# A change to a kernel

A Trainium2 kernel in raw Bass. Each change is traced through the code before it is run; then its result is given, and at the end why.

## The inputs

From the reference program:

~~~python
D_MODEL = 2048
BATCH = 1
SEQ = 256
DEPTH = 1
CHUNK = 64
D_MIX = D_MODEL
D_LRU = D_MIX // 2
D_POOL = D_MIX - D_LRU
LRU_HEADS = 16
LRU_HEAD_DIM = D_LRU // LRU_HEADS
CONV_WIDTH = 4
LRU_C = 8.0
POOL_WINDOWS = (2, 4, 8, 16)
POOL_GROUPS = len(POOL_WINDOWS)
POOL_GROUP_DIM = D_POOL // POOL_GROUPS
D_FF = ((8 * D_MODEL + 3 * 256 - 1) // (3 * 256)) * 256
N_MOD = 6
EPS = 1e-6
N_HEADS_MLA = 8
Q_LORA_RANK = 512
KV_LORA_RANK = 512
QK_NOPE_DIM = 128
QK_ROPE_DIM = 64
QK_HEAD_DIM = QK_NOPE_DIM + QK_ROPE_DIM
V_HEAD_DIM = 128
MLA_WIDTH = N_HEADS_MLA * V_HEAD_DIM
N_HEADS_SB = 8
SB_HEAD_DIM = 128
SB_WIDTH = N_HEADS_SB * SB_HEAD_DIM
D_FF_2 = -(-8 * D_MODEL // (3 * 256)) * 256
D_IN = Q_LORA_RANK + KV_LORA_RANK + QK_ROPE_DIM + 3 * SB_WIDTH + 2 * D_MODEL
Q_BLOCK = 128
ROPE_THETA = 10000.0
_drawn_inputs = setup_inputs
def setup_inputs(seed=0):
    out = dict(first_inputs(seed))
    for name, value in second_inputs(seed + 1).items():
        if name != "x":
            out[name + "_2"] = value
    return out
def setup_inputs(seed=0):
    import zlib
    import numpy as np
    out = dict(_drawn_inputs(seed))
    spreads = {}
    factors = {'g_norm_mix': 3.612,
     'b_conv': 4.468,
     'b_rg_a': 8.0,
     'b_rg_i': 8.0,
     'ls_pool': 2.705,
     'g_norm_ffn': 3.661,
     'g_norm1_2': 7.178,
     'g_norm2_2': 4.204,
     'g_q_latent_2': 8.0,
     'g_kv_latent_2': 8.0,
     'g_q_head_2': 8.0,
     'g_k_head_2': 8.0}
    for name, (base, spread) in spreads.items():
        noise = np.random.default_rng([zlib.crc32(name.encode()), seed]).standard_normal(out[name].shape)
        drawn = base * np.exp(spread * noise) if base else spread * noise
        out[name] = __import__('jax').numpy.asarray(drawn.astype(out[name].dtype))
    for name, factor in factors.items():
        out[name] = (out[name] * factor).astype(out[name].dtype)
    return out
~~~

## The kernel

This version passes the check below. Parts that the changes do not touch are left out, as marked.

~~~python
import numpy as np
from contextlib import ExitStack
import concourse.bass as bass
from concourse import mybir
F32 = mybir.dt.float32
F32R = mybir.dt.float32r
I32 = mybir.dt.int32
ALU = mybir.AluOpType
ACT = mybir.ActivationFunctionType
AX_X = mybir.AxisListType.X
T = 256
D = 2048
# ... lines 13 to 39 left out
A_LAT, B_LAT, C_LAT = A_WIN2 + 3, B_WIN2 + 3, C_FFN1 + 1 + 1
A_PROJ, B_PROJ, C_PROJ = A_LAT + 2, B_LAT + 2, C_LAT + 4
A_END, C_END = A_PROJ + 2 + 2 * ND, C_PROJ + 2 * ND
# ... lines 43 to 110 left out
        before = [n for n in range(max(s - 8, RING3[1][0]), s) if place_of(n) == place_of(s)]
# ... lines 112 to 118 left out
class Count:
# ... lines 120 to 123 left out
    def leave(self, turns):
        assert self.at - self.start == self.per, (self.at - self.start, self.per)
        self.at, self.per = self.start + self.per * turns, 0
    def value(self, more=0, times=1, over=1):
        n = (self.at + more) // over * times
        if not self.per:
            return n
        assert self.per % over == 0
        return self.turn * (self.per // over * times) + n
class Counts:
    def __init__(self):
        self.unit, self.sub = Count(), Count()
# ... lines 136 to 144 left out
    def leave(self, turns):
        for count in self.all.values():
            count.leave(turns)
# ... lines 148 to 154 left out
def build(nc, x, c_rows, positions, rows_src, weights, ada_w, base_const, att_const, rg_a, rg_i, w_pool, out):
    w_in, w_out, w_gate, w_up, w_down, w_in2, w_uq, w_ukv, w_pa, w_pb, w_out2, w_ffin2, w_ffout2 = weights
    with ExitStack() as ctx:
# ... lines 158 to 166 left out
        R = place("R", [P, 88, T])
# ... lines 168 to 204 left out
        rf = R[:, :, :].rearrange("p a b -> p (a b)")
# ... lines 206 to 208 left out
        tiles = lambda a, n: rf[:, a * T:(a + n) * T]
# ... lines 210 to 213 left out
        CRAW = R[0:32, 2, 0:P]
        PRAW = R[:, 0:2, :].rearrange("p a (b c) -> p (a b) c", c=P)
        CON = tiles(64, 7)
        CS = [tiles(71, 1), tiles(72, 1)]
        PS = [ctx.enter_context(nc.psum_tensor(f"PS{i}", [P, 2, 512], F32)) for i in range(4)]
        PAIR = dict(A=PS[0], B=PS[1], C=PS[2], D=PS[3])
        flat = lambda pair: PAIR[pair][:, :, :].rearrange("p a b -> p (a b)")
        four = lambda pair: flat(pair).rearrange("p (a b) -> p a b", a=4)
        SMALL, MISC = PS[3][:, 0, :], PS[3][:, 1, :]
# ... lines 223 to 226 left out
        KPE = tiles(87, 1)
# ... lines 228 to 236 left out
        POOLED = [YF[:, 12:16, :], R[:, 16:20, :]]
# ... lines 238 to 252 left out
        bank = lambda pair, n: PAIR[pair][:, n, :]
# ... lines 254 to 258 left out
        sem = lambda n: ctx.enter_context(nc.semaphore(n))
        raw_in = [sem(f"raw_in{i}") for i in range(4)]
        hi_done, lo_done, pe_sub = sem("hi_done"), sem("lo_done"), sem("pe_sub")
# ... lines 262 to 266 left out
        free = {p: sem(f"free_{p}") for p in "ABC"}
# ... lines 268 to 273 left out
        act_chain, dve_chain, pool_chain = sem("act_chain"), sem("dve_chain"), sem("pool_chain")
# ... lines 275 to 294 left out
        hd_sq, hd_ss, hd_ms, hd_rt, rope_in, rope_swap, hd_scaled = (
            sem(n) for n in ("hd_sq", "hd_ss", "hd_ms", "hd_rt", "rope_in", "rope_swap", "hd_scaled"))
# ... lines 297 to 304 left out
        def _(sp):
            c = Counts()
            def slot_free():
                last = 2 * (c.unit.at - 4)
                if any(first <= last < end for first, end in NATIVE):
                    sp.wait_ge(pe_sub, last + 2)
# ... lines 311 to 467 left out
        def _(pool):
            c = Counts()
            def ada(layer, col):
                for k in range(KT):
                    if layer == 0:
                        slot = ada_slot(c.ada.at)
                        if slot >= 8 and ada_uses(c.ada.at) == 0:
                            pool.wait_ge(pe_sub, 2 * U_WOUT1)
# ... lines 476 to 492 left out
            def step(ins):
                c.chain.at += 1
                ins.then_inc(pool_chain, 1)
                pool.wait_ge(pool_chain, c.chain.value())
# ... lines 497 to 534 left out
            pool.wait_ge(free["B"], B_PROJ + 2)
# ... lines 536 to 549 left out
        def _(act):
            c = Counts()
            def step(ins):
                c.chain.at += 1
                ins.then_inc(act_chain, 1)
                act.wait_ge(act_chain, c.chain.value())
            def hi(n=1):
                for _ in range(n):
# ... lines 558 to 561 left out
                    if c.sub.at >= 26:
                        act.wait_ge(pe_sub, c.sub.value(1 - deep))
# ... lines 564 to 567 left out
            def copy_out(pair, dst, func=ACT.Copy):
                act.wait_ge(pe_sub, c.sub.value(-2))
# ... lines 570 to 623 left out
            def affine(k, n, shift, pairs):
# ... lines 625 to 628 left out
                for t in range(4):
                    if n in (0, 2) and t == 2:
                        ins.then_inc(ft_two, 1)
                    ins = nc.scalar.activation(FT[n % 4][:, t, :], PAIR[pairs[q % 2]][:, tb, t * P:(t + 1) * P],
                                               ACT.Identity, scale=MC[:, 4 * q + t:4 * q + t + 1],
                                               bias=MOD[:, shift + 4 * q + t:shift + 4 * q + t + 1])
                ins.then_inc(ft_in, 1)
            def boundary(k, groups, shift, pairs):
                to_ft = lambda n: affine(k, n, shift, pairs)
# ... lines 638 to 672 left out
            def ffn(k, skip, final=False):
                def gate():
                    act.wait_ge(pe_sub, c.sub.value(-2))
# ... lines 676 to 686 left out
                def high(src, ready, value):
# ... lines 688 to 690 left out
                    if deep:
                        act.wait_ge(pe_sub, c.sub.value(1 - deep))
# ... lines 693 to 696 left out
                def by_sevens(skip, body):
# ... lines 698 to 700 left out
                    for turn in range(N_SEVEN):
                        first = SUB_SEVEN + PER_SEVEN * turn
                        for at in range(PER_SEVEN):
# ... lines 704 to 724 left out
                            if at == 16:
                                act.wait_ge(pe_sub, first + 12)
# ... lines 727 to 793 left out
            def conv_first_tap(t):
                nc.scalar.activation(R[:, 24 + t, :], R[:, t, :], ACT.Identity, scale=tap(3, t),
                                     bias=PRM[:, COL["b_conv"] + t:COL["b_conv"] + t + 1]).then_inc(conv_first, 1)
            def sigmoids(n):
                act.wait_ge(rg_mm, 4 * n + 4)
                name, kind = ("b_rg_a", "b_rg_i")[n // 2], n // 2
                for t in range(n % 2 * 4, n % 2 * 4 + 4):
                    nc.scalar.activation(R[:, 32 + 8 * kind + t, :], flat("C")[:, t % 4 * T:(t % 4 + 1) * T],
# ... lines 802 to 812 left out
            act.wait_ge(pe_sub, 20)
            nc.scalar.activation(tiles(0, 4), flat("A"), ACT.Copy).then_inc(free["A"], 1)
            hi(2)
            act.wait_ge(pe_sub, 22)
            nc.scalar.activation(tiles(4, 4), flat("B"), ACT.Copy).then_inc(free["B"], 1)
            act.wait_ge(pe_sub, 24)
# ... lines 819 to 822 left out
            for s in range(2, 24):
# ... lines 824 to 833 left out
                if s in (17, 18):
                    act.wait_ge(c8_done, 1)
                    act.wait_ge(rg_sig, 8)
                    for t in range(4 * (s - 17), 4 * (s - 17) + 4):
                        nc.scalar.activation(R[:, t, :], R[:, 32 + t, :], ACT.Exp, scale=SM[:, t:t + 1])\
# ... lines 839 to 843 left out
                if s in (21, 22):
                    act.wait_ge(a_done, 8)
                    for t in range(4 * (s - 21), 4 * (s - 21) + 4):
                        nc.scalar.activation(R[:, 32 + t, :], R[:, 32 + t, :], ACT.Tanh, scale=SM[:, t:t + 1])\
# ... lines 848 to 851 left out
            act.wait_ge(pe_sub, 48)
# ... lines 853 to 890 left out
            for s in range(16):
# ... lines 892 to 894 left out
                if s in (3, 5):
                    n = (s - 3) // 2
                    nc.scalar.activation(YF[:, 4 * n:4 * n + 4, :], R[:, 4 * n:4 * n + 4, :], ACT.Square)\
# ... lines 898 to 910 left out
            for hp in range(4):
                for s in range(16):
                    hi()
                    if s == 1 and hp == 0:
                        act.wait_ge(pe_sub, c.sub.value(-2))
                        nc.scalar.activation(KPE, PAIR["C"][:, 0, 0:T], ACT.Copy).then_inc(free["C"], 1)
# ... lines 917 to 925 left out
                    if s == 7 and hp == 1:
                        act.wait_ge(lat_ev, 1)
                        nc.scalar.activation(HQ[:, :, 0:T], R[:, 0:4, :], ACT.Copy).then_inc(h_hi, 1)
# ... lines 929 to 933 left out
                    if s == 13 and hp == 0:
                        act.wait_ge(ang_done, 2)
                        for n in range(2):
                            nc.scalar.activation(CS[n], tiles(74 + n, 1), ACT.Sin).then_inc(trig_done, 1)
                    if s == 15:
                        act.wait_ge(y_mm, hp + 1)
                        nc.scalar.activation(yf[:, (8 + 2 * hp) * T:(10 + 2 * hp) * T], PAIR["C"][:, 0, :], ACT.Copy)\
# ... lines 941 to 962 left out
            split([(lat_ev, 1)], src=R, first=1)
            for n in range(7):
# ... lines 965 to 972 left out
                if n == 3:
                    act.wait_ge(free["A"], A_LAT - 1)
                    act.wait_ge(free["C"], C_LAT)
                    nc.scalar.activation(tiles(77, 1), KPE, ACT.Square).then_inc(hd_sq, 1)
# ... lines 977 to 989 left out
            for hp in range(4):
                if hp in (0, 3):
                    hi()
                if hp == 0:
                    act.wait_ge(pe_sub, 2 * (U_LAT + 7))
# ... lines 995 to 1007 left out
                nc.scalar.activation(SC, PAIR["B"][:, :, 0:384], ACT.Copy).then_inc(pt_ev, 1)
# ... lines 1009 to 1031 left out
        def _(dve):
            c = Counts()
            def step(ins):
                c.chain.at += 1
                ins.then_inc(dve_chain, 1)
                dve.wait_ge(dve_chain, c.chain.value())
            def lo(n=1):
                for _ in range(n):
                    half, slot = (c.sub.at - (SUB_AFTER if c.sub.at >= SUB_SEVEN else 0)) % 2, c.unit.at % 4
                    j, _ = ring(c.sub.at)
                    dve.wait_ge(hi_done, c.sub.value(1) - native_before(c.sub.at))
                    nc.vector.tensor_tensor(WLO[j][:, :, :], RAW[slot][:, 2 * half:2 * half + 2, :],
                                            WHI[j][:, :, :].bitcast(F32), ALU.subtract).then_inc(lo_done, 1)
                    c.sub.at += 1
                    c.unit.at += half
# ... lines 1047 to 1069 left out
            def ada_end():
                dve.wait_ge(ada_red, c.ada_group.value(1))
                if c.ada_group.at < 4:
                    q = c.ada_group.at
                    quad = lambda t: t[:, 0:32].rearrange("p (w n) -> p w n", w=2)[:, :, 4 * q:4 * q + 4]
                    nc.vector.tensor_tensor(quad(MOD), SMALL[:, 0:8].rearrange("p (w n) -> p w n", w=2), quad(PRM), ALU.add)\
# ... lines 1076 to 1121 left out
            def gated(src, k, n):
                dve.wait_ge(gt_row, 16 * (k + 1))
                return nc.vector.tensor_tensor(TMP, src, row(GT_ROW, n), ALU.mult)
            def add_gated(k, n):
                nc.vector.tensor_tensor(chunk(X, n), TMP, chunk(X, n), ALU.add).then_inc(x_step, 1)
                dve.wait_ge(x_step, 4 * k + n + 1)
            def last_half(pair, k, tb, freed, end):
# ... lines 1129 to 1131 left out
                else:
                    dve.wait_ge(pe_sub, end)
                ins = nc.vector.tensor_tensor(TMP[:, tb, :], PAIR[pair][:, tb, :], GT_ROW[:, 1536:2048], ALU.mult)
# ... lines 1135 to 1180 left out
            def boundary(pair, k, freed, squares):
                end = c.sub.value()
                to_h = lambda n: h_piece(k, n)
                if k == 3:
                    lo()
                if k > 1:
                    last_half(pair, k - 1, 0, freed, end)
                if k == 2:
                    lo()
# ... lines 1190 to 1195 left out
                if k == 1:
                    lo()
# ... lines 1198 to 1201 left out
                lo()
# ... lines 1203 to 1207 left out
                lo()
                to_h(3)
                x_hat(k, 5)
                lo()
# ... lines 1212 to 1215 left out
                lo(2)
                to_h(6)
                to_h(7)
            def residual(pair, k, n, freed):
                dve.wait_ge(pe_sub, c.sub.value(-2))
                gated(PAIR[pair][:, :, :], k, n).then_inc(free[pair], 1)
                dve.wait_ge(free[pair], freed)
                add_gated(k, n)
            def win_body(layer=None, skip=0):
                for s in range(16):
                    if s >= skip:
                        lo()
                    if layer is not None:
                        ada_beside(layer, s, 16)
            def ffn(k, a_free, c_free, skip, layers):
                def product(back=2):
                    dve.wait_ge(pe_sub, c.sub.value(-back))
# ... lines 1233 to 1239 left out
                def add_down(n, back=2):
                    dve.wait_ge(pe_sub, c.sub.value(-back))
                    pair = "AC"[n % 2]
                    nc.vector.tensor_tensor(chunk(yt, n), PAIR[pair][:, :, :], chunk(yt, n), ALU.add)\
                        .then_inc(free[pair], 1)
                    return pair
                def fold(n):
                    step(gated(chunk(yt, n), k, n))
# ... lines 1248 to 1250 left out
                def last_gated(n):
                    dve.wait_ge(pe_sub, c.sub.value(-2))
                    pair = "AC"[n % 2]
                    gated(PAIR[pair][:, :, :], k, n).then_inc(free[pair], 1)
                def last_added(n):
                    dve.wait_ge(free["AC"[n % 2]], freed[n])
                    add_gated(k, n)
# ... lines 1258 to 1282 left out
                def by_sevens():
# ... lines 1284 to 1286 left out
                    for turn in range(N_SEVEN):
                        first = SUB_SEVEN + PER_SEVEN * turn
                        for at in range(PER_SEVEN):
# ... lines 1290 to 1307 left out
                            if at == 19:
                                dve.wait_ge(q1_copied, turn + 1)
                                dve.wait_ge(pe_sub, first + 16)
# ... lines 1311 to 1313 left out
                            if at == 20:
                                dve.wait_ge(pe_sub, first + 17)
# ... lines 1316 to 1320 left out
                            if at == GATE_END + 3:
                                dve.wait_ge(pe_sub, first + GATE_END)
# ... lines 1323 to 1325 left out
                            if at == UP_END + 3:
                                dve.wait_ge(pe_sub, first + UP_END)
# ... lines 1328 to 1340 left out
                def body(skip=0, subs=24, up=True, previous=True, layer=None, early=False):
                    for s in range(subs):
                        if s >= skip:
                            lo()
# ... lines 1345 to 1371 left out
                for s in range(16):
                    lo()
# ... lines 1374 to 1386 left out
                for s in range(16):
                    lo()
# ... lines 1389 to 1453 left out
            def convolution(t):
                dve.wait_ge(conv_first, t + 1)
                for n, j in enumerate((2, 1, 0)):
# ... lines 1457 to 1459 left out
                    nc.vector.scalar_tensor_tensor(R[:, 24 + t, s:T], R[:, t, 0:T - s], tap(j, t), R[:, 24 + t, s:T],
# ... lines 1461 to 1463 left out
            lo(2)
            for _ in range(4):
                ada_rest()
            for s in range(2, 24):
                lo()
                if s < 10:
                    convolution(s - 2)
                for _ in range(ADA_IN_W_IN[s]):
                    ada_rest()
            dve.wait_ge(a_done, 8)
            dve.wait_ge(rg_mm, 16)
            step(nc.vector.tensor_tensor(tiles(48, 8), tiles(0, 8), tiles(0, 8), ALU.mult))
            dve.wait_ge(tanh_done, 8)
            nc.vector.scalar_tensor_tensor(tiles(48, 8), tiles(48, 8), 1.0, tiles(32, 8), ALU.add, ALU.mult)\
                .then_inc(m2_done, 1)
            dve.wait_ge(rg_sig, 16)
            dve.wait_ge(conv_step, 24)
            step(nc.vector.tensor_tensor(tiles(40, 8), tiles(40, 8), tiles(24, 8), ALU.mult))
            for _ in range(8):
                ada_rest()
            dve.wait_ge(root_done, 1)
            step(nc.vector.tensor_tensor(tiles(40, 8), tiles(40, 8), tiles(32, 8), ALU.mult))
            for t in range(8):
                ins = nc.vector.tensor_tensor_scan(R[:, 24 + t, :], R[:, t, :], R[:, 40 + t, :], 0.0, ALU.mult, ALU.add)
            step(ins)
            dve.wait_ge(gelu_done, 1)
            dve.wait_ge(pooled_mm, 2)
            for q in range(2):
                nc.vector.tensor_tensor(YF[:, 4 * q:4 * q + 4, :], R[:, 24 + 4 * q:28 + 4 * q, :],
                                        R[:, 8 + 4 * q:12 + 4 * q, :], ALU.mult).then_inc(yf_quad, 1)
            def residual_of(n, last, freed):
                dve.wait_ge(pe_sub, 2 * U_WOUT1 + last + 1)
                pair = W_OUT1_PAIR[n]
                gated(PAIR[pair][:, :, :], 0, n).then_inc(free[pair], 1)
                dve.wait_ge(free[pair], freed)
                add_gated(0, n)
            for _ in range(24):
                ada_rest()
            residual_of(0, 15, 3)
            for _ in range(10):
                ada_rest()
            residual_of(1, 19, 4)
            for _ in range(8):
                ada_rest()
            residual_of(2, 23, 2)
            for _ in range(len(ADA_REST) - ADA_FIRST - 50):
                ada_rest()
            last_half("B", 0, 0, 4, 0)
            ada_end()
            c.unit.at, c.sub.at = U_FFN1, 2 * U_FFN1
            modulation(COL["g_norm_ffn"], mod_at(0, 4), 10)
            boundary("B", 1, 4, 8)
            ffn(1, A_FFN1, C_FFN1, 6, (0, 1))
            modulation(COL["g_norm1_2"], mod_at(1, 1), 16, COL["g_norm_final"])
            boundary("C", 2, C_FFN1, 16)
            for s in range(6, 16):
                lo()
                if 7 <= s < 15:
                    tb, q = divmod(s - 7, 4)
                    at = X[:, tb, q * 512:(q + 1) * 512]
                    step(nc.vector.scalar_tensor_tensor(at, at, RS[:, 2 * tb:2 * tb + 1], GF_ROW[:, q * 512:(q + 1) * 512],
                                                        ALU.mult, ALU.mult))
            win_body(1)
            win_body(1)
            for s in range(16):
                lo()
                ada_beside(1, s, 16)
                if s == 6:
                    dve.wait_ge(lat_sq, 2)
                    half = YF[:, 0:8, :].rearrange("p (n h t) c -> p n h (t c)", n=2, h=2)
                    step(nc.vector.tensor_tensor(half[:, :, 0, :], half[:, :, 0, :], half[:, :, 1, :], ALU.add))
                    nc.vector.tensor_tensor(YF[:, 0:5:4, :], YF[:, 0:5:4, :], YF[:, 1:6:4, :], ALU.add)\
                        .then_inc(lat_folded, 1)
                if s == 14:
                    dve.wait_ge(lat_rt, 1)
                if s in (14, 15):
                    n = s - 14
                    name = ("g_q_latent_2", "g_kv_latent_2")[n]
                    for t in range(4):
                        ins = nc.vector.scalar_tensor_tensor(R[:, 4 * n + t, :], R[:, 4 * n + t, :],
                                                             PRM[:, COL[name] + t:COL[name] + t + 1], YF[:, 8 + n, :],
                                                             ALU.mult, ALU.mult)
            ins.then_inc(lat_ev, 1)
            lo(2)
            whole, turns, ang = tiles(73, 1).bitcast(I32), tiles(76, 1), tiles(77, 1)
# ... lines 1549 to 1565 stand in the diff
                step(nc.vector.tensor_scalar(r, r, shift, 3.1415925, ALU.add, ALU.min))
                nc.vector.tensor_scalar(r, r, -3.1415925, None, ALU.max).then_inc(ang_done, 1)
            both = lambda at: CON[:, at:at + 384].rearrange("p (a b) -> p a b", a=1).to_broadcast([P, 2, 384])
            for hp in range(4):
                for s in range(16):
                    lo()
                    if s == 2:
                        dve.wait_ge(z_mm, hp + 1)
                        step(nc.vector.scalar_tensor_tensor(three(78), PAIR["C"][:, :, 0:384], 128 ** -0.5,
                                                            both(SB_ONE), ALU.mult, ALU.mult))
                        nc.vector.tensor_tensor(three(78), three(78), both(SB_NEG), ALU.add).then_inc(z_dve, 1)
                    if s == 6:
                        dve.wait_ge(z_act, hp + 1)
                        if hp:
                            dve.wait_ge(a_act, hp)
                        nc.vector.scalar_tensor_tensor(tiles(84, 3), tiles(78, 3), 0.0, tiles(81, 3), ALU.max, ALU.add)\
                            .then_inc(sp_done, 1)
                    if s == 9:
                        dve.wait_ge(u_mm, hp + 1)
                        nc.vector.tensor_tensor(three(84), three(78), PS[3][:, :, 0:384], ALU.subtract)\
                            .then_inc(w_dve, 1)
                    if s == 8 and hp == 1:
                        c.quad.at += 1
# ... lines 1589 to 1596 stand in the diff
            lo(2)
            def merge_b(g):
                dve.wait_ge(pe_sub, c.sub.value())
                nc.vector.tensor_tensor(tiles(48 + 4 * g, 4), flat("C"), tiles(48 + 4 * g, 4), ALU.mult)\
                    .then_inc(free["C"], 1)
            col = lambda name: PRM[:, COL[name]:COL[name] + 1]
            def rope_gains(hp):
                dve.wait_ge(hd_sq, 1 + 3 * (hp + 1))
                if hp == 0:
                    nc.vector.tensor_scalar(KPE, KPE, col("k_rope"), None, ALU.mult).then_inc(rope_in, 1)
                nc.vector.tensor_scalar(R[:, 16 + hp, :], R[:, 16 + hp, :], col("q_rope"), None, ALU.mult)\
                    .then_inc(rope_in, 1)
            def fold_squares(hp):
                dve.wait_ge(hd_sq, 1 + 3 * (hp + 1))
                for nope, rope, rows in ((78, 80, slice(0, 64)), (79, 80, slice(64, P)), (81, 77, slice(0, 64)),
                                         (82, 77, slice(64, P))):
                    ins = nc.vector.tensor_tensor(R[rows, nope, :], R[rows, rope, :], R[rows, nope, :], ALU.add)
                ins.then_inc(hd_folded, 1)
            def nope_scaled(hp):
                dve.wait_ge(hd_rt, hp + 1)
                for a in range(2):
                    nc.vector.scalar_tensor_tensor(R[:, 8 + 2 * hp + a, :], R[:, 8 + 2 * hp + a, :], col("g_q_head_2"),
# ... lines 1619 to 1632 stand in the diff
                    ins = nc.vector.tensor_tensor(R[h, KR(hp, a), :], R[h, 87, :], R[h, 75 + a, :], ALU.mult)
                ins.then_inc(hd_scaled, 1)
            split(1, src=R, first=1)
            for n in range(7):
                if n == 4:
                    rope_gains(0)
                    fold_squares(0)
                if n == 5:
# ... lines 1641 to 1646 stand in the diff
                    split(1, first=n + 1)
                if n == 3:
                    step(nc.vector.memset(tiles(28, 4), 0.0))
                if n == 5:
                    rope_scaled(0)
                    rope_gains(1)
            for hp in range(4):
                dve.wait_ge(s_mm, hp + 1)
                step(nc.vector.scalar_tensor_tensor(SC, PAIR["A"][:, :, 0:384], 192 ** -0.5, both(MLA_NEG), ALU.mult,
                                                    ALU.add))
                for a in range(2):
                    for qb, (k0, k1) in enumerate(((0, 128), (128, 384))):
                        n = 2 * a + qb
                        ins = nc.vector.tensor_reduce(SM[:, n:n + 1], SC[:, a, k0:k1], AX_X, ALU.max)
                step(ins)
                nc.vector.tensor_scalar(SM[:, 0:4], SM[:, 0:4], -1.0, None, ALU.mult).then_inc(s_dve, 1)
                if hp == 1:
                    rope_gains(3)
                if hp < 3:
                    nope_scaled(hp + 1)
                lo(2)
                dve.wait_ge(p_act, hp + 1)
                step(nc.vector.reciprocal(SM[:, 8:12], SM[:, 4:8]))
                for a in range(2):
                    for qb, (k0, k1) in enumerate(((0, 128), (128, 384))):
                        n = 8 + 2 * a + qb
                        ins = nc.vector.tensor_scalar(SC[:, a, k0:k1], SC[:, a, k0:k1], SM[:, n:n + 1], None, ALU.mult)
                ins.then_inc(p_dve, 1)
                if hp == 0:
                    rope_gains(2)
                if hp < 2:
                    fold_squares(hp + 2)
                if hp < 3:
                    rope_scaled(hp + 1)
                merge_b(hp)
                lo(2)
                if hp == 2:
                    split(1, first=0)
            split(1, first=1)
            ga = lambda g: tiles(32 + 4 * g, 4)
            def merge_a_gated(n):
                dve.wait_ge(pe_sub, 2 * U_PROJ + 16 + 4 * (n + 1))
                c.chain.at += 1
                nc.vector.tensor_tensor(ga(MERGED[n]), flat("AB"[n % 2]), ga(MERGED[n]), ALU.mult).then_inc(dve_chain, 1)
            def merge_a_added(n):
                pair, g = "AB"[n % 2], MERGED[n]
                dve.wait_ge(dve_chain, c.chain.value())
                dve.wait_ge(free["C"], C_PROJ)
                nc.vector.tensor_tensor(chunk(yt, g), ga(g).rearrange("p (a b) -> p a b", a=2),
                                        tiles(48 + 4 * g, 4).rearrange("p (a b) -> p a b", a=2), ALU.add)\
                    .then_inc(free[pair], 1)
            for n in range(4):
                for t in range(4):
                    if n or t >= 2:
                        lo()
                    if t == 0 and n >= 2:
                        split_merged(n - 2)
                    if n and t == 1:
                        merge_a_gated(n - 1)
                    if n and t == 2:
                        merge_a_added(n - 1)
            lo()
# ... lines 1709 to 1716 stand in the diff
                        lo()
# ... lines 1718 to 1724 stand in the diff
            end = c.sub.value()
            for tb in range(2):
                last_half("C", 3, tb, C_END, end)
            assert c.unit.at == N_UNITS
        @block.tensor
        def _(pe):
            c = Counts()
            def mm(o, a, b, start, stop=False):
                return nc.tensor.matmul(o, a, b, start=start, stop=stop, skip_group_check=True)
            def low_ready(more=0):
                at = c.sub.at + more
                pe.wait_ge(lo_done, c.sub.value(more + 1) - native_before(at))
            def sub(pair, src, k0, first, last, kind="W", counted=True, middle=lambda: None):
                (j, _), used, o = ring(c.sub.at), c.all[pair], PAIR[pair]
                low_ready()
                if first and used.at:
                    pe.wait_ge(free[pair], used.value())
                for k in range(8 if kind == "K" else 0):
                    kk, n = k0 + k, slice(k % 4 * P, (k % 4 + 1) * P)
                    mm(o[:, 0, 0:T], WHI[j][:, k // 4, n], src[:, kk, 0:T], first and k == 0)
                    mm(o[:, 0, 0:T], WHI[j][:, k // 4, n], src[:, kk, T:2 * T], False)
                    ins = mm(o[:, 0, 0:T], WLO[j][:, k // 4, n], src[:, kk, 0:T], False, last and k == 7)
                for k in range(0 if kind == "K" else 2):
                    kk, begin, end = k0 + k, first and k == 0, last and k == 1
                    if kind == "W":
                        for t in range(4):
                            dst, n = o[:, t // 2, (t % 2) * T:(t % 2 + 1) * T], slice(t * P, (t + 1) * P)
                            mm(dst, WHI[j][:, k, n], src[:, kk, 0:T], begin and t % 2 == 0)
                            mm(dst, WHI[j][:, k, n], src[:, kk, T:2 * T], False)
                            ins = mm(dst, WLO[j][:, k, n], src[:, kk, 0:T], False, end)
                    if kind == "T":
                        for tb in range(2):
                            hi_x = src[:, kk, tb * P:(tb + 1) * P]
                            lo_x = src[:, kk, T + tb * P:T + (tb + 1) * P]
                            mm(o[:, tb, :], hi_x, WHI[j][:, k, :], begin)
                            mm(o[:, tb, :], lo_x, WHI[j][:, k, :], False)
                            ins = mm(o[:, tb, :], hi_x, WLO[j][:, k, :], False, end)
                    if k == 0:
                        middle()
                ins.then_inc(pe_sub, 1)
                c.sub.at += 1
                used.at += last and counted
            def by_tokens(pair, src, k0, first, before=lambda tb: None, middle=lambda: None,
                          counted=True, second=lambda tb: None):
                used, o, js = c.all[pair], PAIR[pair], [ring(c.sub.at + i)[0] for i in range(2)]
                if first and used.at:
                    pe.wait_ge(free[pair], used.value())
                for tb in range(2):
                    before(tb)
                    for i in range(2):
                        if tb == 0:
                            if i == 1:
                                middle()
                            low_ready(i)
                        if i == 1:
                            second(tb)
                        for k in range(2):
                            kk = k0 + 2 * i + k
                            hi_x = src[:, kk, tb * P:(tb + 1) * P]
                            lo_x = src[:, kk, T + tb * P:T + (tb + 1) * P]
                            mm(o[:, tb, :], hi_x, WHI[js[i]][:, k, :], first and i + k == 0)
                            mm(o[:, tb, :], lo_x, WHI[js[i]][:, k, :], False)
                            ins = mm(o[:, tb, :], hi_x, WLO[js[i]][:, k, :], False, not first and i + k == 2)
                        if tb == 1:
                            ins.then_inc(pe_sub, 1)
                    if tb == 0 and not first:
                        ins.then_inc(pe_tb, 1)
                c.sub.at += 2
                used.at += counted and not first
            def group(pair, src=H, k0=0, units=4, kind="W", quads=None, ada_after=None, counted=True, then={},
                      order=range(4), turned=None, tail=False):
                begin = 0
                if turned is not None:
                    k, pairs = turned
                    base = 8 * (k - 1)
                    def before(tb):
                        if tb == 0:
                            pe.wait_ge(ada_bias, c.ada_group.value())
                            pe.wait_ge(row_ev, k)
                            pe.wait_ge(free[pairs[1]], c.all[pairs[1]].value())
# ... lines 1805 to 1834 left out
            def ada_sum(acc=ACC):
# ... lines 1836 to 1838 left out
                for j in range(8):
                    ins = mm(SMALL[:, j:j + 1], acc[:, j * P:(j + 1) * P], ones[:, 0:1], True, True)
# ... lines 1841 to 1861 left out
            def stay_warm(pair, n):
                for _ in range(n):
                    nc.tensor.transpose(PAIR[pair][:, 1, 0:P], ident, ident)
            def turn(k, n, pairs):
# ... lines 1866 to 1869 left out
                for t in range(4):
                    at = (4 * q + t) * P
                    ins = nc.tensor.transpose(PAIR[pairs[q % 2]][:, tb, t * P:(t + 1) * P], x_hat_of(k)[:, tb, at:at + P],
# ... lines 1873 to 1891 left out
            def native(pair, src, quad, first, last, kind, then={}):
                used, o = c.all[pair], PAIR[pair]
                for s in range(2):
# ... lines 1895 to 1907 left out
                    ins.then_inc(pe_sub, 1)
# ... lines 1909 to 1912 left out
            def native_by_tokens(pair, src, middle):
                w = [raw_of(c.sub.at + s) for s in range(2)]
                for tb in range(2):
                    for t0 in range(4):
                        ins = mm(PAIR[pair][:, tb, :], src[:, t0, tb * P:(tb + 1) * P], w[t0 // 2][:, t0 % 2, :], False,
                                 t0 == 3)
                        if tb and t0 % 2:
                            ins.then_inc(pe_sub, 1)
# ... lines 1921 to 1925 left out
            def ffn(k, beside, gate_at):
# ... lines 1927 to 1947 left out
                def piece(out_, high, low, first, last):
# ... lines 1949 to 1954 left out
                    ins.then_inc(pe_sub, 1)
# ... lines 1956 to 1962 left out
                def both_halves(one, two, at, first, last):
# ... lines 1964 to 1971 left out
                    ins.then_inc(pe_sub, 1)
# ... lines 1973 to 2085 left out
            def gates(n):
# ... lines 2087 to 2095 left out
                for t in range(n % 2 * 4, n % 2 * 4 + 4):
                    mm(flat("C")[:, t % 4 * T:(t % 4 + 1) * T], tiles(48 + 4 * kind, 4)[:, t * P:(t + 1) * P],
                       R[:, 24 + t, :], True, True).then_inc(rg_mm, 1)
# ... lines 2099 to 2157 left out
            def logits(hp):
# ... lines 2159 to 2163 left out
                for a, h in heads_of(hp):
                    q, k = R[:, 8 + h, :], R[:, 16 + h, :]
                    mm(PAIR["C"][:, a, 0:256], k[:, 0:P], q, True, True)
                    ins = mm(PAIR["C"][:, a, 256:384], k[:, P:T], q[:, P:T], True, True)
# ... lines 2168 to 2179 left out
            def weighted(hp):
                pe.wait_ge(a_act, hp + 1)
                for a, h in heads_of(hp):
                    w, o = three(81)[:, a, :], PAIR["C"][:, 0, a * T:(a + 1) * T]
# ... lines 2184 to 2200 left out
            def swaps(hp):
                if hp == 0:
                    pe.wait_ge(rope_in, 1)
                    mm(SMALL[:, 0:T], CON[:, PERM:PERM + P], KPE, True, True).then_inc(rope_swap, 1)
                pe.wait_ge(rope_in, hp + 2)
                mm(SMALL[:, T:2 * T], CON[:, PERM:PERM + P], R[:, 16 + hp, :], True, True).then_inc(rope_swap, 1)
# ... lines 2207 to 2217 left out
            for hp in range(4):
# ... lines 2219 to 2221 left out
                for a, h in heads_of(hp):
                    q, qr, k, kr = R[:, 8 + h, :], R[:, 16 + hp, :], R[:, h, :], R[:, KR(hp, a), :]
                    for qs, ks, at in ((slice(0, P), slice(0, P), slice(0, 128)),
                                       (slice(P, T), slice(0, T), slice(128, 384))):
                        mm(PAIR["A"][:, a, at], q[:, qs], k[:, ks], True)
                        ins = mm(PAIR["A"][:, a, at], qr[:, qs], kr[:, ks], False, True)
# ... lines 2228 to 2233 left out
                def probabilities_turn():
# ... lines 2235 to 2237 left out
                    for a in range(2):
                        for b in range(3):
                            n = slice(b * P, (b + 1) * P)
                            ins = nc.tensor.transpose(PAIR["B"][:, a, n], SC[:, a, n], ident)
# ... lines 2242 to 2271 left out
def kernel(**inputs):
# ... lines 2273 to 2276 left out
    def dram(name, a):
        a = np.ascontiguousarray(a)
        arrays[f"in_{name}"] = a
        return nc.dram_tensor(f"in_{name}", a.shape, mybir.dt.from_np(a.dtype), kind="ExternalInput").ap()
    ktiles = lambda name: dram(name, np.asarray(inputs[name]).reshape(np.shape(inputs[name])[-2:]))\
# ... lines 2282 to 2287 left out
    for name, n in PARAMS:
        source = {"q_rope": "g_q_head_2", "k_rope": "g_k_head_2"}.get(name, name)
        a = dram(f"row_{name}", np.asarray(inputs[source]).reshape(1, -1))
# ... lines 2291 to 2304 left out
    gates = [dram(n, np.asarray(inputs[n])[0]).rearrange("(t e) i j -> e i t j", e=2) for n in ("w_rg_a", "w_rg_i")]
    w_pool = dram("w_pool", np.asarray(inputs["w_pool"])[0]).rearrange("g (k p) n -> p (g k) n", p=P)
    base = np.zeros((P, N_BASE), np.float32)
    base[:, IDENT:IDENT + P] = np.eye(P)
    base[:, ONES:ONES + P] = 1.0
    for g in range(4):
        for t in range(16):
            base[:, INV + 16 * g + t] = np.float32(1.0) / np.float32(min(t + 1, 2 << g))
    i = np.arange(P)
    row, col = i[:, None], i[None, :]
    con = np.zeros((P, N_CONST), np.float32)
# ... lines 2316 to 2319 left out
    one = np.ones((P, 3 * P), np.float32)
    one[:, 0:P] = one[:, 2 * P:] = row < col
    con[:, SB_ONE:SB_ONE + 3 * P] = one
    con[:, SB_NEG:SB_NEG + 3 * P] = (one - 1) * np.float32(1e30)
    for at in (0, 2 * P):
        con[:, MLA_NEG + at:MLA_NEG + at + P] = np.where(col <= row, 0, -1e30)
    con[:, FREQ] = np.float32(10000.0) ** (-(i % 32).astype(np.float32) / np.float32(32))
    con[:, SIGN] = np.where(i % 64 < 32, -1, 1)
    out = nc.dram_tensor("out_0", (T, D), F32, kind="ExternalOutput").ap()
    c_rows = [dram(n, np.asarray(inputs[n]).reshape(16, P)) for n in ("c", "c_2")]
    build(nc, dram("x", np.asarray(inputs["x"])[0]), c_rows, dram("positions", inputs["positions_2"]), rows_src, weights,
# ... lines 2331 to 2333 left out
~~~

## The check

Each version is built for the chip and then run in the instruction-level simulator with its race detector on. The run must end, and the outputs must be finite and agree with the reference within bounds. A version can fail by a data race, a semaphore race, a deadlock, NaN or inf, wrong values, a read of memory that it has not written, or a refusal by the build. The simulator fills memory that was never written with NaN and refuses most reads of bytes that still belong to an earlier tile.

## Change 1, to the kernel above

~~~diff
--- before.py
+++ after.py
@@ -1549,17 +1549,17 @@
             c1 = 6.28125
             c2 = float(np.round((2 * np.pi - c1) * 2 ** 20) / 2 ** 20)
             c3 = float(2 * np.pi - c1 - c2)
-            def angle(n):
+            def angle_turns(n):
                 if n == 0:
                     dve.wait_ge(con_in, 16)
                     dve.wait_ge(pos_in, 16)
                     step(nc.vector.tensor_copy(turns, whole))
                     step(nc.vector.tensor_scalar(ang, turns, CON[:, FREQ:FREQ + 1], None, ALU.mult))
-                quarter, shift = ((0.25, float(np.pi / 2)), (0.0, 0.0))[n]
-                r = tiles(74 + n, 1)
-                step(nc.vector.tensor_scalar(turns, ang, float(1 / (2 * np.pi)), quarter, ALU.mult, ALU.add))
+                step(nc.vector.tensor_scalar(turns, ang, float(1 / (2 * np.pi)), (0.25, 0.0)[n], ALU.mult, ALU.add))
                 step(nc.vector.tensor_copy(whole, turns))
                 step(nc.vector.tensor_copy(turns, whole))
+            def angle(n):
+                r, shift = tiles(74 + n, 1), (float(np.pi / 2), 0.0)[n]
                 step(nc.vector.scalar_tensor_tensor(r, turns, -c1, ang, ALU.mult, ALU.add))
                 step(nc.vector.scalar_tensor_tensor(r, turns, -c2, r, ALU.mult, ALU.add))
                 step(nc.vector.scalar_tensor_tensor(r, turns, -c3, r, ALU.mult, ALU.add))
@@ -1589,8 +1589,10 @@
                         dve.wait_ge(h_hi, c.quad.value())
                         nc.vector.tensor_tensor(HQ[:, :, T:2 * T], R[:, 0:4, :], HQ[:, :, 0:T].bitcast(F32),
                                                 ALU.subtract).then_inc(h_quad, 1)
-                    if s in (7, 11) and hp == 0:
-                        angle((s - 7) // 4)
+                    if hp == 0 and s in (7, 11):
+                        angle_turns((s - 7) // 4)
+                    if hp == 0 and s in (8, 12):
+                        angle((s - 8) // 4)
                     if s == 15 and hp == 0:
                         dve.wait_ge(trig_done, 2)
                         step(nc.vector.tensor_scalar(CS[1], CS[1], CON[:, SIGN:SIGN + 1], None, ALU.mult))
@@ -1619,14 +1621,13 @@
                                                    R[:, 73 + a, :], ALU.mult, ALU.mult)
                     nc.vector.scalar_tensor_tensor(R[:, 2 * hp + a, :], R[:, 2 * hp + a, :], col("g_k_head_2"),
                                                    R[:, 75 + a, :], ALU.mult, ALU.mult)
+            def rotated(n, tile, swapped):
+                dve.wait_ge(rope_swap, swapped)
+                step(nc.vector.tensor_tensor(R[:, 86, :], SMALL[:, n * T:(n + 1) * T], CS[1], ALU.mult))
+                step(nc.vector.tensor_tensor(tile, tile, CS[0], ALU.mult))
+                step(nc.vector.tensor_tensor(tile, tile, R[:, 86, :], ALU.add))
             def rope_scaled(hp):
-                dve.wait_ge(rope_swap, hp + 2)
-                for n, tile in ((0, KPE), (1, R[:, 16 + hp, :])):
-                    if n == 0 and hp:
-                        continue
-                    step(nc.vector.tensor_tensor(R[:, 86, :], SMALL[:, n * T:(n + 1) * T], CS[1], ALU.mult))
-                    step(nc.vector.tensor_tensor(tile, tile, CS[0], ALU.mult))
-                    step(nc.vector.tensor_tensor(tile, tile, R[:, 86, :], ALU.add))
+                rotated(1, R[:, 16 + hp, :], hp + 2)
                 for a in range(2):
                     h = slice(64 * a, 64 * a + 64)
                     nc.vector.tensor_tensor(R[h, 16 + hp, :], R[h, 16 + hp, :], R[h, 73 + a, :], ALU.mult)
@@ -1641,6 +1642,7 @@
                     fold_squares(1)
                 lo()
                 if n == 5:
+                    rotated(0, KPE, 1)
                     nope_scaled(0)
                 lo()
                 if n in (1, 2):
@@ -1709,8 +1711,9 @@
             split_merged(2)
             lo()
             merge_a_gated(3)
+            lo()
             merge_a_added(3)
-            lo(2)
+            lo()
             for g in range(4):
                 for s in range(8):
                     if g or s >= 4:
@@ -1718,7 +1721,12 @@
                     if g == 0 and s == 4:
                         split_merged(3)
                     if g and s == 1:
-                        residual("BA"[g % 2], 2, g - 1, (A_PROJ if g % 2 else B_PROJ) + 1 + g // 3)
+                        pair = "BA"[g % 2]
+                        dve.wait_ge(pe_sub, c.sub.value(-2))
+                        gated(PAIR[pair][:, :, :], 2, g - 1).then_inc(free[pair], 1)
+                    if g and s == 2:
+                        dve.wait_ge(free[pair], (A_PROJ if g % 2 else B_PROJ) + 1 + g // 3)
+                        add_gated(2, g - 1)
             modulation(COL["g_norm2_2"], mod_at(1, 4), 22)
             boundary("B", 3, B_PROJ + 2, 21)
             ffn(3, A_END, C_END, 6, (1, None))
~~~

### Trace

1. The hunks, in order.
   - `angle` is split into `angle_turns` and `angle` (tiles 73 to 77, `ang_done`, `dve_chain`).
   - The calls move from s = 7, 11 to s = 7, 8, 11, 12 of head pair 0.
   - `rope_scaled` gives its KPE part to a new helper `rotated(n, tile, swapped)` (SMALL, which is bank 0 of PS[3]; tile 86; CS; `rope_swap`).
   - `rotated(0, KPE, 1)` is called at n == 5, before `nope_scaled(0)`.
   - One `lo()` moves between `merge_a_gated(3)` and `merge_a_added(3)` (free["B"], `dve_chain`).
   - `residual` for w_out2 is opened out, with the gated product at s == 1 and the addition at s == 2 (TMP, `free`, `x_step`).

2. The angle split. Does anything overwrite `turns` (tile 76) or `ang` (tile 77) between s = 7 and s = 8? In hp = 0, the Vector work after s = 7 is `lo()`, which touches only WLO, RAW and WHI, and at s = 9 a write of three(84). The s = 8 block with HQ is for hp == 1. For n = 0, `angle_turns(0)` ends with `step(... copy(turns, whole))` at s = 7, and `angle(0)` reads `turns` at s = 8 in three chained `step`s. `angle_turns(1)` overwrites `turns` at s = 11, after those waits. For n = 1 the pair is s = 11 and s = 12. Each `r` (74, then 75) is first written by the -c1 instruction before it is read. The quarter 0.25 or 0.0 and the shift pi/2 or 0.0 keep their pairing. Values are unchanged.

3. Can the later `ang_done` stall ScalarE? ScalarE waits `ang_done >= 2` at s == 13, after its own `hi()` for s = 13. The Vector queue reaches `angle(1)` at s = 12 after `lo()` for s = 12, which needs only `hi_done` up to that sub, already given. The Sin copies then raise `trig_done` to 2, and the Vector queue waits for that at s == 15. Its `lo()`s for s = 13 to 15 need hi of s = 13 to 15, and ScalarE gets past the Sin once `ang_done` is 2. No cycle.

4. The merge hunk. `merge_a_gated(3)` raises `c.chain.at` and issues the product without a wait on `dve_chain`. `lo()` neither steps `dve_chain` nor touches tiles 32 to 63. `merge_a_added(3)` then waits `c.chain.value()`, which still names the product. The loop for n = 1 to 3 already uses gated at t == 1, a `lo()`, and added at t == 2. free["B"] rises one `lo()` later. The ScalarE and TensorE order around this point is left out, but the `lo()` moved forward consumes a sub that needs only `hi_done`. Nothing printed makes that hi wait for the addition.

5. The residual hunk. With g = 1, pair is "A", because "BA"[1] is "A". At s == 1 the wait is `c.sub.value(-2)`, as `residual` had it, and the product into TMP increments free["A"]. After the `lo()` of s == 2 comes the wait for A_PROJ + 1 + 0, then `add_gated(2, 0)`. With g = 2 the pair is "B" and the value B_PROJ + 1. With g = 3 the pair is "A" and the value A_PROJ + 1 + 1. Does another write land in TMP between the two? `lo()` writes WLO, and `split_merged(3)` belongs to g == 0. `add_gated` waits `x_step` itself, so the next TMP write is ordered. This holds.

6. The KPE rotation. TensorE runs, in `swaps(0)`: wait `rope_in >= 1`; `mm(SMALL[:, 0:T], ..., KPE)` with `rope_swap` +1; wait `rope_in >= 2`; `mm(SMALL[:, T:2 * T], ..., R[:, 16])` with `rope_swap` +1. The old `rope_scaled(0)` waited `rope_swap >= 2` before either read of SMALL. The new `rotated(0, KPE, 1)` waits only for 1. The bytes it needs, SMALL[:, 0:256], are complete at 1, and KPE may then be overwritten, since the first matmul has finished reading it. So the values are sound as far as addresses go.

7. Are the two halves in different banks? SMALL is `PS[3][:, 0, :]`, 512 fp32, which is 2 KiB and exactly one bank. Columns 0 to 255 and 256 to 511 share it on all four quadrants. The Trainium skill's PSUM page states that a TensorE write and a VectorE read of one bank and quadrant at once raise `PSUM_COLLISION`, even at disjoint columns, and that guarding must go by bank. So the question is whether the second matmul is ordered against the read.

8. What orders them? At n == 4 the Vector queue issues `rope_gains(0)`, which raises `rope_in` by 1 for KPE and then by 1 for R[:, 16]. By n == 5 `rope_in` reaches 2, so TensorE is not held between its two matmuls: the second follows the first at once. The Vector queue, waiting at `rope_swap >= 1`, is released by the first one's completion while the second is streaming or about to. The earlier waits in n == 5 are `fold_squares(1)` on `hd_sq >= 7`, produced by ScalarE squares, and one `lo()` on `hi_done`. The latter reaches TensorE through `pe_sub` of an earlier sub. None names `rope_swap` 2. `nope_scaled(0)` with its `hd_rt` wait comes after the read, so it cannot help.

9. Could `swaps(0)` lie so early on TensorE that a `pe_sub` wait behind `lo()` covers it? It needs `rope_in`, which is raised in n == 4, so it runs no earlier than that; its call is in left-out lines. A `hi` of unit 5 looks back by the ring depth, so the printed lines give no cover. The opposite order is also possible: if the call came after the sub that the second `lo()` of n == 5 serves, the read before that `lo()` would block. The call site is not printed, so that stays only a possibility.

10. The remaining part: `rope_scaled(0)` waits `hp + 2 = 2` and reads SMALL[:, T:2T]; for hp = 1 it waits 3. Those follow the last matmul into the bank. The next `swaps(1)` needs `rope_in >= 3`, raised by `rope_gains(1)` after `rope_scaled(0)`. That gating keeps TensorE off the bank while the Vector engine reads it, and it is what the new early read lacks against the second matmul of `swaps(0)`. Tile 86 and KPE are chained by `step`. CS[1] was signed at s == 15 of hp 0.

11. Weighing. Angle, merge and residual hold on the printed lines. The fault met first is expected at `rotated(0, KPE, 1)`: a VectorE read of PS[3] bank 0 with a TensorE write of the same bank unordered beside it. A stall from the unprinted `swaps(0)` position is a lesser possibility. The forecast is a race report of the PSUM bank kind.

Verdict before the run: it fails with a data race (chance of passing: 20 in 100).

### Result

The version failed with a data race.

~~~text
PsumBankConflict: PSUM bank conflict (core 0): DVE READ(PS3) and the earlier PE WRITE(PS3) both use PSUM bank 6, partitions 0-31, and nothing orders them: the earlier instruction is PE instruction #6890 and engine DVE is only synchronized with PE instructions through #6889.
Prior Instruction I-13906 :  PE Matmult wait:S[rope_in]>=2 out=[dt.float32@PS3_set+256:[[1024, 128], [1, 256]]] in=[dt.float32@R_49_set+4096:[[22528, 128], [1, 256]], dt.float32@R_49_set+16384:[[22528, 128], [1, 128]]] start_tensor_calc=True stop_tensor_calc=True tile_size=(128, 128) tile_position=(0, 0)  update:S[rope_swap]++1
Current Instruction I-6300 : DVE TensorTensor wait:S[rope_swap]>=1 out=[dt.float32@R_49_set+22016:[[22528, 128], [1, 256]]] in=[dt.float32@PS3_set:[[1024, 128], [1, 256]], dt.float32@R_49_set+18432:[[22528, 128], [1, 256]]] op=AluOpType.mult  update:S[dve_chain]++1
~~~

## Trying a fix

Steps 7 and 8 found this fault: the TensorTensor released by rope_swap>=1 reads PS3 (PSUM bank 6) while Matmult #6890, started by rope_in>=2, writes PS3_set+256. DVE knows PE only through #6889. The KPE call needs a wait for both increments.

~~~diff
--- before.py
+++ after.py
@@ -1643,5 +1643,5 @@
                 lo()
                 if n == 5:
-                    rotated(0, KPE, 1)
+                    rotated(0, KPE, 2)
                     nope_scaled(0)
                 lo()
~~~

Count 2 is raised by the second matmul of swaps(0), so both writes to the bank precede the read; swaps(1) stays behind rope_in >= 3, raised after rope_scaled(0). A stall is unlikely, because rope_gains(0) at n == 4 has already raised rope_in to 2 and the second matmul directly follows the first. The left-out lines could hide a second fault in tile 86 or in the merge and residual hunks, which on the printed lines look ordered. Chance of passing: 89 in 100.

The patched version passed the check.

The pass confirms that a wait for both increments orders the KPE read after the second matmul. The patch cures the fault. It gives up only the KPE read's start before that matmul ends; the rotation keeps its new place before `nope_scaled(0)`. The run showed no second place that needs mending: for head pair 0 `rope_scaled` waits `hp + 2`, and `swaps(1)` is held behind `rope_in >= 3`. The other hunks passed together, none tested alone, and the patched version was not run on a chip.

## Why change 1 failed

The rule that decides goes by PSUM bank, or by bank and quadrant, not by address. It stands in the message and on the Trainium skill's PSUM page. Before the change `rope_scaled(0)` waited `hp + 2`, which is 2, ahead of its KPE read, so both matmuls of `swaps(0)` had completed. By the skill page a chip could be harmed too; whether the two accesses overlap in time there is not run.

The trace in hindsight. The forecast before the run was right. Steps 7 and 8 decided it, and step 6 counted the two increments correctly.

Step 9 rested on left-out lines, since the call of `swaps(0)` is not printed. Its doubt whether an earlier `pe_sub` wait covers the second matmul is settled by the message, which shows no such order. The patched version, which waits for 2 at the same place, passed, and that settles the stall doubt of steps 9 and 11. The pass also leaves the angle, merge and residual changes standing in the simulator, as a whole and not each alone. Step 4 rested partly on left-out lines and said so. Step 10 is complete only for head pair 0: `rope_gains(2)` stands before `rope_scaled(1)` and `rope_gains(3)` before `rope_scaled(2)`, so `rope_in` does not keep `swaps(2)` and `swaps(3)` off the bank during those reads. What does so stands in left-out lines, and the change does not alter the order of these calls.

To carry over. When a wait on a PSUM result is lowered to an earlier count, check whether a matmul that the wait no longer covers writes the same 2 KiB bank and quadrants, even at other columns, and whether anything orders it against the read.
